# A change to a kernel

A Trainium2 kernel in raw Bass. Each change is traced through the code before it is run; then its result is given, and at the end why.

## The inputs

From the reference program:

~~~python
D_MODEL = 1024
BATCH = 1
SEQ = 512
DEPTH = 2
GRID_W = 64
CTX_LEN = 256
N_EVEN = (DEPTH + 1) // 2
N_ODD = DEPTH // 2
HEAD_DIM = 64
ATTN_HEADS = (D_MODEL // 2) // HEAD_DIM
ATTN_KV_HEADS = ATTN_HEADS // 4
ATTN_GROUP = ATTN_HEADS // ATTN_KV_HEADS
WINDOW = 128
ATTN_BLOCK = 128
ROPE_BASE = 10000.0
HGRN_EXPAND = 128
HGRN_WIDTH = D_MODEL // 2
HGRN_HEADS = HGRN_WIDTH // HGRN_EXPAND
HGRN_DK = HGRN_EXPAND
HGRN_DV = HGRN_EXPAND
CHUNK = 64
RET_HEADS = 4
RET_DK = D_MODEL // RET_HEADS
RET_DV = 2 * RET_DK
RET_BASE = 10000.0
FFN_HIDDEN = -(-8 * D_MODEL // (3 * 256)) * 256
A_Q = ATTN_HEADS * HEAD_DIM
A_KV = ATTN_KV_HEADS * HEAD_DIM
EVEN_PARTS = (('a_q', A_Q), ('a_k', A_KV), ('a_v', A_KV), ('b_q', HGRN_WIDTH), ('b_ff', HGRN_WIDTH),
              ('b_fb', HGRN_WIDTH), ('b_i', HGRN_WIDTH), ('b_g', HGRN_WIDTH))
EVEN_IN = A_Q + 2 * A_KV + 5 * HGRN_WIDTH
EVEN_OUT = A_Q + HGRN_HEADS * HGRN_DV
ODD_OUT = RET_HEADS * RET_DV
EPS = 1e-6
DEPTH_2 = 1
def setup_inputs(seed=0):
    out = dict(first_inputs(seed))
    for name, value in second_inputs(seed + 1).items():
        if name != "x":
            out[name + "_2"] = value
    return out
def setup_inputs(seed=0):
    import zlib
    import numpy as np
    out = dict(_drawn_inputs(seed))
    spreads = {}
    factors = {'norm_g': 4.55,
     'attn_qk_norm_g': 8.0,
     'attn_sink': 8.0,
     'hgrn_out_norm_g': 8.0,
     'hgrn_lb': 8.0,
     'norm_w_2': 7.304,
     'ada_b_2': 8.0,
     'a_log_2': 2.966,
     'dn_norm_w_2': 8.0,
     'final_norm_w_2': 2.786}
    for name, (base, spread) in spreads.items():
        noise = np.random.default_rng([zlib.crc32(name.encode()), seed]).standard_normal(out[name].shape)
        drawn = base * np.exp(spread * noise) if base else spread * noise
        out[name] = jnp.asarray(drawn.astype(out[name].dtype))
    for name, factor in factors.items():
        out[name] = (out[name] * factor).astype(out[name].dtype)
    return out
~~~

## The kernel

This version passes the check below. Parts that the changes do not touch are left out, as marked.

~~~python
from collections import namedtuple
from contextlib import ExitStack
import numpy as np
import concourse.bass as bass
from concourse import mybir
F32 = mybir.dt.float32
F32R = mybir.dt.float32r
U32 = mybir.dt.uint32
ALU = mybir.AluOpType
ACT = mybir.ActivationFunctionType
AX_X = mybir.AxisListType.X
P = 128
D = 1024
DC = D // P
LAT, CTX = 512, 256
TOK = LAT + CTX
# ... lines 17 to 21 left out
GLA_H = 4
DN_H = 8
NEG = -1e30
def constants():
    f = np.float32
# ... lines 27 to 33 stand in the diff
        for i in range(32):
            rot[b + i, b + 32 + i] = -1.0
# ... lines 36 to 69 left out
    first = np.where((k >= P) & (k <= q + P), 0.0, NEG)
# ... lines 71 to 79 left out
    row_of = np.zeros((P, 6, 8), f)
# ... lines 81 to 83 left out
    half = np.arange(P) // 64
    chunk = np.arange(5)
    rows = 2 * chunk[None, :, None] + half[:, None, None] == np.arange(10)[None, None, :]
# ... lines 87 to 151 left out
        self.part = part
        self.at = next(part, None)
# ... lines 154 to 159 left out
def wait(eng, sem, count):
    if not isinstance(count, int) or count > 0:
        eng.wait_ge(sem, count)
# ... lines 163 to 168 left out
    first = min(peel, pairs)
    if pairs - first == 1:
        first = pairs
# ... lines 172 to 179 left out
def program(nc, io):
    plan = []
    for name, n, kc, nt in STREAM:
        src, first = SHARED.get(name, (name, 0))
# ... lines 184 to 187 left out
    with ExitStack() as top:
        def sem(name):
            return top.enter_context(nc.semaphore(name))
        places = {}
        def sb(scope, name, shape, dtype=F32):
            size = -(-int(np.prod(shape[1:])) * 4 // 32) * 32
            at = room.take(size)
            scope.callback(room.give, at, size)
            places[name] = at
            return nc.alloc_sbuf_tensor_at(name, shape, dtype, offset=at)
        def psum(scope, name, shape):
            return scope.enter_context(nc.psum_tensor(name, shape, F32))
        def stage_block():
# ... lines 201 to 207 stand in the diff
        scale_of = sb(top, "scale_of", [P, 2, 2, 2, DC])
        scale_2 = sb(top, "scale_2", [P, DC])
        def cols(name):
            a, b = SMALL[name]
            return small[:, a:b]
        eps_col = cols("eps")
        small_loaded, loaded = sem("vectors_loaded"), sem("inputs_loaded")
# ... lines 215 to 220 left out
        def issue(sp, parity_of, t_expr, src, index, words):
            wait(sp, lo_ready, t_expr - 1)
# ... lines 223 to 431 left out
        def chain(jobs, acc, ahead=False):
# ... lines 433 to 502 left out
            def of_pe(pe):
                for w in tiles:
                    kc, nt = w.kc, w.words // w.kc
                    hi = w_hi[:, w.index % 2, 0:w.words].rearrange("p (k n) -> p k n", k=kc)
                    lo = w_lo[:, w.index % 2, 0:w.words].rearrange("p (k n) -> p k n", k=kc)
# ... lines 508 to 541 left out
        def share_weight_buffers(scope):
# ... lines 543 to 545 left out
            ring.buffers = [sb(scope, f"shared{shared_scopes[0]}_w_{part}", [P, 2, SLOT], F32R) for part in ("hi", "lo")]
            scope.callback(drop)
        shared_scopes = [0]
        ALL = [(0, LAT), (LAT, CTX)]
        ONLY_LAT = [(0, LAT)]
        def feature_units(segs, nt=256):
# ... lines 552 to 558 stand in the diff
            S = norm_sem
            done = {k: norm_done.get(k, 0) for k in S}
            sums = 1 if beside else DC
            def source(scope):
                if home is not None:
                    squares, rstd, total = home
                    if total is None:
                        total = psum(scope, f"norm{n}_total", [P, 2, 512])
                else:
                    squares = sb(scope, f"norm{n}_squares", [P, 2, T])
                    rstd = sb(scope, f"norm{n}_rstd", [P, T])
                    total = psum(scope, f"norm{n}_total", [P, 2, 512])
                scaled = squares
                def of_act(act, behind_squares=None):
                    for landed_sem, count in inputs:
                        act.wait_ge(landed_sem, count)
                    for c in range(0 if beside else DC):
                        if c >= 2:
                            act.wait_ge(S["summed"], done["summed"] + c - 1)
# ... lines 578 to 587 left out
                def root(act):
                    act.wait_ge(S["summed"], done["summed"] + sums)
                    for b, (s, m, _, _) in enumerate(groups):
                        last = nc.scalar.activation(rstd[:, s:s + m], total[:, b, 0:m], ACT.Sqrt, bias=eps_col,
                                                    scale=1.0 / D)
                    last.then_inc(S["root"], 1)
                def take_hi(act, c):
                    if shifts is not None:
                        shifts["act"](act, c)
                    act.wait_ge(S["scaled"], done["scaled"] + c + 1)
                    if shifts is not None:
                        act.wait_ge(shifts["ready"], c // 4 + 1)
                    for s, m, _, b in groups:
# ... lines 601 to 609 stand in the diff
                            nc.tensor.matmul(total[:, b, 0:m], ones[:], rstd[:, s:s + m], start=True, stop=False)
                        pe.wait_ge(S["squares"], done["squares"] + DC)
                        for b, (s, m, _, _) in enumerate(groups):
                            mm = nc.tensor.matmul(total[:, b, 0:m], ones[:], squares[:, (DC - 1) % 2, s:s + m],
                                                  start=False, stop=True)
                        mm.then_inc(S["summed"], 1)
                    for c in range(0 if beside else DC):
                        pe.wait_ge(S["squares"], done["squares"] + c + 1)
                        for b, (s, m, _, _) in enumerate(groups):
# ... lines 619 to 624 stand in the diff
                    if scales is not None:
                        for c in range(scales_ahead):
                            scales(dve, c)
                        for landed_sem, count in inputs:
                            dve.wait_ge(landed_sem, count)
                    dve.wait_ge(S["root"], done["root"] + 1)
                    nc.vector.reciprocal(rstd[:], rstd[:]).then_inc(S["rstd"], 1)
                    dve.wait_ge(S["rstd"], done["rstd"] + 1)
                    def low(c):
                        dve.wait_ge(S["hi"], done["hi"] + c + 1)
# ... lines 635 to 638 left out
                        last.then_inc(S["lo"], 1)
                    for c in range(DC):
                        if c >= 2:
                            dve.wait_ge(S["lo"], done["lo"] + c - 1)
# ... lines 643 to 648 left out
                        last.then_inc(S["scaled"], 1)
# ... lines 650 to 685 left out
        cut_sem = {"hi": sem("cut_hi"), "lo": sem("cut_lo")}
# ... lines 687 to 693 left out
                        nc.scalar.copy(hi[:, bass.ds(c, 1), :], src[:, bass.ds(c, 1), :]).then_inc(cut_sem["hi"], 1)
                def of_dve(dve):
                    with dve.Fori(0, chunks) as c:
                        dve.wait_ge(cut_sem["hi"], c + (base + 1))
                        nc.vector.tensor_tensor(lo[:, bass.ds(c, 1), :], src[:, bass.ds(c, 1), :],
                                                hi[:, bass.ds(c, 1), :].bitcast(F32), ALU.subtract)\
                            .then_inc(cut_sem["lo"], 1)
                return dict(act=of_act, pe=None, dve=of_dve, ready=cut_sem["lo"], first=base)
# ... lines 702 to 727 left out
                            .then_inc(ffn_sem["hi"], 1)
# ... lines 729 to 731 left out
                        wait(dve, ffn_sem["lo"], t + base)
# ... lines 733 to 736 left out
                        dve.wait_ge(ffn_sem["hi"], t + (base + 1))
# ... lines 738 to 740 left out
                            .then_inc(ffn_sem["lo"], 1)
# ... lines 742 to 746 left out
                    return dict(act=None, pe=None, dve=None, ready=ffn_sem["lo"], first=base)
# ... lines 748 to 752 left out
                                sp.wait_ge(ffn_sem["lo"], base + HALF)
# ... lines 754 to 796 left out
        def add_residual(segs, gates, per_tile, loaded=None, sums=None):
# ... lines 798 to 812 left out
        x_ctx = [None]
# ... lines 814 to 834 left out
        def modulation(tiles, conds, buffer, product, again=False):
# ... lines 836 to 872 left out
            def spread(first, count, over, then=None):
                def part(t):
                    return range(first + count * t // over, first + count * (t + 1) // over)
                def of_sp(sp, t):
                    if first == 0 and t == 0:
                        load_conds(sp)
                    for n in part(t):
                        load(sp, n)
                def of_act(act, t):
                    if first == 0 and t == 0:
                        silu_conds(act)
                def of_dve(dve, t):
                    for n in part(t):
                        sum_up(dve, n)
                    dve.wait_ge(mod_summed, sums_before(part(t).stop))
                    if then is not None and t == over - 1:
                        then(dve)
                return dict(sp=of_sp, act=of_act, dve=of_dve)
            def beside(needed, free, then=None, conds_at=None):
# ... lines 892 to 949 left out
            conds_c[0].update(modulation(tiles, conds_c[0]["at"], sb(scope, "mod_slots_c", [P, 2, D]),
                                         side_product[0]))
# ... lines 952 to 963 left out
        def group(layer, which, v, first, tokens):
            return (first, tokens, lambda c: scale_of[:, layer, which, v, c:c + 1],
                    lambda c: mods[:, layer, 24 * which + c, v:v + 1])
# ... lines 967 to 969 left out
        def copy_units(buf, first, per_tile=2, func=ACT.Identity):
# ... lines 971 to 995 left out
        x_lat = sb(first_scope, "x_lat_in", [P, DC, LAT])
        x_ctx[0] = sb(first_scope, "x_ctx_in", [P, DC, CTX])
# ... lines 998 to 1022 left out
        def shift_act(act, c):
            if c < 2:
                half = c
                act.wait_ge(sh["summed"], half + 1)
                nc.scalar.copy(shift_row[:, half, :], p_shift[0:2, :]).then_inc(sh["copied"], 1)
        def shift_dve(dve, c):
            if c % 4 == 0:
                half = c // 4
                dve.wait_ge(sh["turned"], half + 1)
                bias = mod_bias[:, c:c + 4].rearrange("p (c o) -> p c o", o=1).broadcast_to([P, 4, 2])
                nc.vector.tensor_tensor(mods[:, 0, c:c + 4, :], p_shift_t[:, c:c + 4, :], bias, ALU.add).then_inc(sh["ready"], 1)
# ... lines 1034 to 1040 left out
        with stage_block() as block:
            @block.sync
            def _(sp):
                first_mod["load_conds"](sp)
# ... lines 1045 to 1051 stand in the diff
                    first_mod["load"](sp, n)
                shift_load(sp, 0)
# ... lines 1054 to 1063 left out
        hn = {k: sem("headnorm_" + k) for k in ("tables", "squares", "summed", "root", "rstd", "spread", "normed", "rotated",
# ... lines 1065 to 1117 left out
        mixed_0 = sb(mix, "mixed_0", [P, DC, TOK])
# ... lines 1119 to 1122 left out
        bound = sb(gla, "hgrn_bound", [P, 6, GLA_H])
        gla_sem = {k: sem("gla_" + k) for k in ("raw", "sigmoid", "silu")}
# ... lines 1125 to 1131 stand in the diff
            def of_dve(dve, t, u, done, out):
                dve.wait_ge(unit_done, done)
# ... lines 1134 to 1172 left out
        with ExitStack() as scope:
            def beside(name, shape, place):
# ... lines 1175 to 1179 left out
            rows = sb(scope, "head_rows", [10, TOK])
# ... lines 1181 to 1191 left out
            with stage_block() as block:
# ... lines 1193 to 1236 left out
                def _(pe):
# ... lines 1238 to 1246 left out
                    def spread(c):
                        pe.wait_ge(hn["rstd"], 2)
                        if c >= 2:
                            pe.wait_ge(hn["normed"], c - 1)
                        for s, m in SEGS:
                            mm = nc.tensor.matmul(p_spread[:, c % 2, s:s + m], part_of_head[:, c, :], rows[:, s:s + m],
                                                  start=True, stop=True)
                        mm.then_inc(hn["spread"], 1)
# ... lines 1255 to 1270 left out
                def _(dve):
                    more = Woven(beside_heads["dve"](dve))
                    a, b = cols("lb")[:, 0:GLA_H], cols("lb")[:, GLA_H:2 * GLA_H]
                    nc.vector.tensor_tensor(bound[:, 0, :], a, b, ALU.max).then_inc(gs["top"], 1)
                    dve.wait_ge(gs["top"], 1)
                    nc.vector.tensor_tensor(bound[:, 1, :], a, bound[:, 0, :], ALU.subtract)
                    nc.vector.tensor_tensor(bound[:, 2, :], b, bound[:, 0, :], ALU.subtract).then_inc(gs["top"], 1)
                    dve.wait_ge(hn["tables"], 80)
                    def normed(c):
# ... lines 1280 to 1316 left out
        with ExitStack() as scope:
# ... lines 1318 to 1335 left out
            with stage_block() as block:
# ... lines 1337 to 1393 left out
                def _(dve):
# ... lines 1395 to 1415 left out
                    def normalize(n):
                        dve.wait_ge(aw["exp"], n + 1)
                        nc.vector.reciprocal(inverse[:, n % 4:n % 4 + 1], total[:, n % 4:n % 4 + 1])\
                            .then_inc(aw["reciprocal"], 1)
                        dve.wait_ge(aw["reciprocal"], n + 1)
                        keys = row[:, n % 4, 0:keys_of(n // 8)]
                        nc.vector.tensor_scalar(keys, keys, inverse[:, n % 4:n % 4 + 1], None, ALU.mult)\
                            .then_inc(aw["scaled"], 1)
# ... lines 1424 to 1470 left out
        def copy_values(by_head, blocks, first=0, in_order=False):
# ... lines 1472 to 1484 left out
        JOBS = 2 * GLA_H
# ... lines 1486 to 1490 left out
        EO_EARLY = DC - 1
        with ExitStack() as scope:
# ... lines 1493 to 1498 left out
            decay = sb(scope, "hgrn_decay", [P, 2, CH])
# ... lines 1500 to 1505 stand in the diff
            acc1, p_kv = eo_banks[:, early_bank], eo_banks[:, 1 - early_bank]
            p_turned = psum(scope, "hgrn_p_turned", [P, 512])
            p_scores = psum(scope, "hgrn_p_scores", [P, 512])
            p_out = psum(scope, "hgrn_p_out", [P, 2, 512])
# ... lines 1510 to 1514 left out
            def cut_hi(act, c):
                if c == 0:
                    act.wait_ge(unit_done, chained)
                if c >= 4:
                    act.wait_ge(gs["normed"], c - 3)
                nc.scalar.copy(m_hi[:, c, :], mixed_0[:, c, :]).then_inc(cut_sem["hi"], 1)
            def cut_lo(pool, c):
                pool.wait_ge(cut_sem["hi"], c + 1)
                nc.gpsimd.tensor_tensor(m_lo[:, c, :], mixed_0[:, c, :], m_hi[:, c, :].bitcast(F32), ALU.subtract)\
                    .then_inc(cut_sem["lo"], 1)
            def sum_early(pe, u, chunks, of_hi, of_lo):
                w_hi, w_lo = (buf[:, eo_tile % 2, :].rearrange("p (k n) -> p k n", k=DC) for buf in ring.buffers)
                if of_hi:
                    pe.wait_ge(cut_sem["hi"], chunks[-1] + 1)
                    if 0 in chunks:
                        pe.wait_ge(unit_free, chained)
                        if u == 1:
                            pe.wait_ge(gs["states"], JOBS)
                        pe.wait_ge(hi_ready, eo_split + 1)
                        pe.wait_ge(lo_ready, eo_tile + 1)
                if of_lo:
                    pe.wait_ge(cut_sem["lo"], chunks[-1] + 1)
                for k in chunks:
                    for w, x in [(w_hi, m_hi), (w_lo, m_hi)] * of_hi + [(w_hi, m_lo)] * of_lo:
                        for b, (first, m) in enumerate(ALL):
                            nc.tensor.matmul(eo_banks[:, (chained + u) % 2, b, 0:m], w[:, k, u * P:(u + 1) * P],
                                             x[:, k, first:first + m], start=k == 0 and w is w_hi and x is m_hi, stop=False)
# ... lines 1542 to 1564 left out
            def halves(ap):
                return [ap[:, 0:384], ap[:, 384:768]]
            with stage_block() as block:
# ... lines 1568 to 1573 left out
                def _(dve):
# ... lines 1575 to 1601 left out
                    def mask_scores(n):
                        d = n % 2
                        wait(dve, gs["out"], n // 2)
# ... lines 1605 to 1611 left out
                        last.then_inc(gs["masked"], 1)
                    def chain_states(n, first, last):
                        d = n % 2
                        dve.wait_ge(gs["kv"], 2 * n + (1 if first == 0 else 2))
                        for j in range(first, last):
# ... lines 1617 to 1623 left out
                                    .then_inc(gs["link"], 1)
# ... lines 1625 to 1642 stand in the diff
                    dve.wait_ge(gs["bound"], 3)
                    dve.wait_ge(gs["tables"], 32)
                    exponents(0)
                    for x in range(2):
                        nc.vector.memset(scores[x][:], 0.0)
                    nc.vector.memset(p_scores[:], 0.0).then_inc(gs["zeroed"], 1)
# ... lines 1649 to 1651 left out
                    for n in range(JOBS):
# ... lines 1653 to 1670 stand in the diff
                    def logarithm(n):
                        act.wait_ge(gs["f"], n + 1)
                        wait(act, gs["turned"], 2 * (n - 1))
                        nc.scalar.activation(k_end[:, n % 2, :], gate_of(n), ACT.Ln).then_inc(gs["ln"], 1)
                        nc.scalar.activation(gate_of(n), gate_of(n), ACT.Identity, scale=-1.0, bias=1.0)\
                            .then_inc(gs["k"], 1)
                    def exponentials(n):
# ... lines 1678 to 1681 left out
                        wait(act, gs["states"], n - 1)
# ... lines 1683 to 1690 left out
                    def copy_turned(n, half):
                        act.wait_ge(gs["turned"], 2 * n + half + 1)
                        wait(act, gs["kv"], 2 * n)
                        nc.scalar.copy(k_end_tok[:, 3 * half:3 * half + 3, :],
                                       p_turned[:, 0:384].rearrange("p (b n) -> p b n", n=P)).then_inc(gs["turned_read"], 1)
                    def square_out(h):
                        act.wait_ge(gs["out"], h + 1)
                        wait(act, gs["normed"], h)
# ... lines 1699 to 1707 stand in the diff
                    more.upto(begin_of[0] - 20)
                    copy_turned(0, 0)
                    copy_turned(0, 1)
                    for n in range(JOBS):
# ... lines 1712 to 1722 left out
                        if n + 1 < JOBS:
                            more.upto(step_place(n, "turn_a"))
                            copy_turned(n + 1, 0)
                            more.upto(step_place(n, "turn_b"))
# ... lines 1727 to 1734 stand in the diff
                        more.upto(step_place(n, "score"))
# ... lines 1736 to 1743 stand in the diff
                    for n in range(JOBS):
# ... lines 1745 to 1755 left out
                def _(pe):
                    more = Woven(line0["pe"](pe))
                    def turn_keys(n, half):
                        pe.wait_ge(gs["k_scaled"], 2 * n + (1 if half == 0 else 2))
                        wait(pe, gs["turned_read"], 2 * n + half)
# ... lines 1761 to 1764 left out
                    def score(n):
# ... lines 1766 to 1768 left out
                        wait(pe, gs["masked"], n)
# ... lines 1770 to 1778 left out
                    def write_states(n, first, last):
                        d = n % 2
                        values, column = values_of(n)
                        pe.wait_ge(gs["turned_read"], 2 * n + 2)
                        wait(pe, gs["link"], n * LINKS + first)
# ... lines 1784 to 1789 left out
                        mm.then_inc(gs["kv"], 1)
# ... lines 1791 to 1797 stand in the diff
                            def add_scores(e):
# ... lines 1799 to 1801 left out
                            for c in (2 * b, 2 * b + 1):
                                tok = slice(c * 64, c * 64 + 64)
                                for e in range(2):
                                    j = ORDER[e].index(c)
                                    if j:
                                        nc.tensor.matmul(out[:, c % 2 * 64:c % 2 * 64 + 64], state[e][:, j - 1, :],
# ... lines 1808 to 1818 stand in the diff
                    turn_keys(0, 1)
# ... lines 1820 to 1822 left out
                    for n in range(JOBS):
# ... lines 1824 to 1829 stand in the diff
                        if n == JOBS - 1:
# ... lines 1831 to 1842 stand in the diff
                        more.upto(step_place(n, "out"))
# ... lines 1844 to 1860 stand in the diff
        x_ctx[0] = sb(ctx_scope, "x_ctx", [P, DC, CTX])
        x_again = sem("x_loaded_again")
        def ffn_mods(scope):
            made = modulation([(0, m, BOTH) for m in range(32, 40)], sb(scope, "conds_b", [P, 2, D])[:],
                              sb(scope, "mod_slots_b", [P, 2, D]), psum(scope, "mod_product_b", [P, D])[:])
# ... lines 1866 to 1869 left out
        norm_room = ExitStack()
# ... lines 1871 to 1874 left out
        home_b = (nc.alloc_sbuf_tensor_at("norm_b_squares", [P, 2, TOK], F32, offset=room_at),
                  nc.alloc_sbuf_tensor_at("norm_b_rstd", [P, TOK], F32, offset=room_at + 2 * TOK * 4), ffn_banks)
        sums_b = squares_beside(x_all, ALL, home_b)
        with ExitStack() as scope:
            def last_chunk(scope):
                def of_act(act):
                    nc.scalar.copy(m_hi[:, EO_EARLY, :], mixed_0[:, EO_EARLY, :]).then_inc(cut_sem["hi"], 1)
                def of_dve(dve):
                    dve.wait_ge(cut_sem["hi"], DC)
                    nc.vector.tensor_tensor(m_lo[:, EO_EARLY, :], mixed_0[:, EO_EARLY, :], m_hi[:, EO_EARLY, :].bitcast(F32),
                                            ALU.subtract).then_inc(cut_sem["lo"], 1)
                return dict(act=of_act, pe=None, dve=of_dve, ready=cut_sem["lo"], first=0)
# ... lines 1887 to 1909 left out
        with ExitStack() as scope:
# ... lines 1911 to 1917 stand in the diff
                sp.dma_start(conds_c[0]["at"], io["conds"][:, 0:2, :]).then_inc(conds_landed, 16)
            feed_forward(0, f_hi, f_lo, ALL, add_residual(ALL, [gates_of(0, 1, 0), gates_of(0, 1, 1)], 1), norm_b,
                         None, [gates_and_next, rest_of_next], conds_behind_norm, banks=eo_banks)
        norm_room.close()
# ... lines 1922 to 1932 left out
        def x_only(c, s, m):
            return x_lat[:, c, s:s + m]
        with ExitStack() as scope:
            home_d = (sb(scope, "norm_d_squares", [P, 2, LAT]), sb(scope, "norm_d_rstd", [P, LAT]),
# ... lines 1937 to 1943 stand in the diff
                if t < 2:
                    for c in range(4 * t, 4 * t + 4):
                        sums_d["square"](act, c)
                elif t == 2:
                    norm_d["root"](act)
# ... lines 1949 to 2013 left out
        def ret_place(name, shape, at, dtype=F32):
# ... lines 2015 to 2020 left out
        with ExitStack() as scope:
# ... lines 2022 to 2027 left out
            p_scores = psum(scope, "ret_p_scores", [P, 2, 512])
# ... lines 2029 to 2038 left out
                nc.tensor.matmul(p_sum[:], ones[:], rstd[:, h % 2, :], start=True, stop=True).then_inc(rs["summed"], 1)
# ... lines 2040 to 2049 left out
                nc.vector.tensor_tensor(ret_out(h, e), ret_out(h, e), rstd[:, h % 2, :], ALU.mult).then_inc(rs["scaled"], 1)
# ... lines 2051 to 2261 left out
        norm_room = ExitStack()
        home_e = (sb(norm_room, "norm_e_squares", [P, 2, LAT]), sb(norm_room, "norm_e_rstd", [P, LAT]), None)
# ... lines 2264 to 2276 left out
        home_f = (nc.alloc_sbuf_tensor_at("norm_f_squares", [P, 2, LAT], F32, offset=room_at),
                  nc.alloc_sbuf_tensor_at("norm_f_rstd", [P, LAT], F32, offset=room_at + 2 * LAT * 4))
        def sums_of_last():
            made = squares_beside(x_only, ONLY_LAT, home_f)
            made["residual"] = add_residual(ONLY_LAT, [gates_of(1, 1, 0)], 1, None, made)
            return made
# ... lines 2283 to 2289 stand in the diff
        two = ExitStack()
        t_hi = sb(two, "norm_f_hi", [P, DC, LAT], F32R)
        t_lo = sb(two, "norm_f_lo", [P, DC, LAT], F32R)
        NB = LAT // P
        WC = 6
# ... lines 2295 to 2298 left out
        dn = ExitStack()
# ... lines 2300 to 2312 left out
        row_of = sb(dn, "delta_row_of", [P, 6, 8])
# ... lines 2314 to 2326 left out
        banks = [[psum(dn, f"delta_p{a}{b}", [P, LAT]) for b in range(3)] for a in range(2)]
        dc = {k: nc.alloc_semaphore(name="dn_" + k) for k in ("rows", "turned", "columns", "tables", "softplus", "g", "cum",
                                          "ready", "gate", "gate_read")}
        d = {k: nc.alloc_semaphore(name="delta_" + k) for k in (
            "squares", "sums", "roots", "rstd", "unit", "spread", "last", "distances", "exps", "grown", "bg",
            "norms", "turned", "tokens", "grams", "kq", "masked", "lower", "eye", "join", "inverse", "half", "half_read", "step",
            "next", "solved", "solved_read", "seen", "written", "fresh", "stored", "out", "out_read", "y_norms",
# ... lines 2334 to 2340 stand in the diff
                first = SMALL["conv"][0] + 4 * (2 * (pair + 4 * t) + u)
# ... lines 2342 to 2344 left out
                wait(dve, silu_sem, n - 1)
# ... lines 2346 to 2526 left out
                        nc.vector.tensor_copy(last_col[a][:], spread[:, P - 1:LAT:P]).then_inc(d["last"], 1)
# ... lines 2528 to 2615 left out
                            nc.gpsimd.tensor_copy(chunks(m[a][:]), over_chunks(ident[:])).then_inc(d["eye"], 1)
# ... lines 2617 to 2775 left out
        def late_sem(name):
            return last_sem.enter_context(nc.semaphore(name))
# ... lines 2778 to 2782 left out
        def in_arena(name, shape, dtype=F32):
# ... lines 2784 to 2796 left out
        total = sb(two, "dil_total", [P, NB, 2 * WC])
# ... lines 2798 to 2812 left out
        rstd = nc.alloc_sbuf_tensor_at("final_rstd", [P, LAT], F32, offset=places["y_b"] + 2 * LAT * 4)
        acc3 = psum(two, "last_acc", [P, 2, 512])
        fg = psum(two, "last_banks", [P, 6, 512])
        p_scores, p_turned, p_mixed, p_out = (fg[:, 0, :], fg[:, 1, :]), fg[:, 2, :], (fg[:, 3, :], fg[:, 4, :]), fg[:, 5, :]
# ... lines 2817 to 2919 left out
        at = {name: starts[0] for name, starts in line["starts"].items()}
# ... lines 2921 to 3025 left out
                def normalize(j):
                    heads = slice(WC * (j % 2), WC * (j % 2) + WC)
                    dve.wait_ge(dl["mixed"], WC * (j + 1))
                    wait(dve, dl["out"], j - 1)
                    nc.vector.reciprocal(inverse[:, j % 2, :], total[:, j // 2, heads]).then_inc(dl["reciprocal"], 1)
                    dve.wait_ge(dl["reciprocal"], j + 1)
                    nc.vector.tensor_tensor(mixed[:, j % 2, :].rearrange("p (h n) -> p h n", n=64),
                                            p_mixed[j % 2][:, 0:64 * WC].rearrange("p (h n) -> p h n", n=64),
                                            inverse[:, j % 2, :].rearrange("p (h o) -> p h o", o=1).broadcast_to([P, WC, 64]),
                                            ALU.mult).then_inc(dl["normed"], 1)
# ... lines 3036 to 3205 left out
        for half in (0, 1):
# ... lines 3207 to 3227 left out
    io = {k[3:]: nc.dram_tensor(k, a.shape, mybir.dt.from_np(a.dtype), kind="ExternalInput").ap()
          for k, a in arrays.items()}
# ... lines 3230 to 3233 left out
~~~

## The check

Each version is built for the chip and then run in the instruction-level simulator with its race detector on. The run must end, and the outputs must be finite and agree with the reference within bounds. A version can fail by a data race, a semaphore race, a deadlock, NaN or inf, wrong values, a read of memory that it has not written, or a refusal by the build. The simulator fills memory that was never written with NaN and refuses most reads of bytes that still belong to an earlier tile.

## Change 1, to the kernel above

~~~diff
--- before.py
+++ after.py
@@ -27,7 +27,7 @@
     p = np.arange(P)
     out = {}
     out["ident"] = np.eye(P, dtype=f)
-    out["ones"] = np.ones((P, P), f)
+    out["ones"] = np.concatenate([np.ones((P, P), f), np.tile(np.eye(11, dtype=f)[5], (P, 1)), np.zeros((P, 5), f)], axis=1)
     out["ones64"] = np.kron(np.eye(2), np.ones((64, 64))).astype(f)
     rot = np.zeros((P, P), f)
     for b in (0, 64):
@@ -201,7 +201,12 @@
             return nc.Block(no_gpsimd_drain=True)
         small = sb(top, "small", [P, SMALLS])
         ident = sb(top, "ident", [P, P])
-        ones = sb(top, "ones", [P, P])
+        ones_and_row = sb(top, "ones_and_row", [P, P + 16])
+        ones = ones_and_row[:, 0:P]
+        def row_of(r, n):
+            return ones_and_row[:, P + 5 - r:P + 5 - r + n]
+        def from_row(r, n):
+            return ident[0:n, r:r + 1].broadcast_to([n, P])
         stage = sb(top, "stage", [P, 2, SLOT])
         mods = sb(top, "mods", [P, 2, 48, 2])
         ada = sb(top, "ada", [P, 24])
@@ -552,7 +557,8 @@
             return [("F", c, segs) for c in range(0, nt, P)]
         norm_sem = {k: sem("norm_" + k) for k in ("squares", "summed", "root", "rstd", "scaled", "hi", "lo", "added")}
         norms = [0]
-        def norm_split(x_of, groups, hi, lo, inputs=(), scales=None, home=None, shifts=None, scales_ahead=0, beside=False):
+        def norm_split(x_of, groups, hi, lo, inputs=(), scales=None, home=None, shifts=None, scales_ahead=0, beside=False,
+                       hold=None, hold_before=0, hold_behind=0):
             n = norms[0]
             norms[0] += 1
             T = sum(g[1] for g in groups)
@@ -601,9 +607,14 @@
                         last = nc.scalar.activation(hi[:, c, s:s + m], scaled[:, c % 2, s:s + m],
                                                     ACT.Identity, bias=b(c))
                     last.then_inc(S["hi"], 1)
+                def keep_on(times):
+                    for _ in range(times):
+                        unread = total[:, 1, 0:LAT] if hold is None else hold
+                        nc.tensor.matmul(unread, ones[:], x_lat[:, 0, :], start=True, stop=True)
                 def of_pe(pe):
                     for landed_sem, count in inputs:
                         pe.wait_ge(landed_sem, count)
+                    keep_on(hold_before)
                     if beside:
                         pe.wait_ge(S["added"], done["added"] + DC - 2)
                         for b, (s, m, _, _) in enumerate(groups):
@@ -619,6 +630,7 @@
                             mm = nc.tensor.matmul(total[:, b, 0:m], ones[:], squares[:, c % 2, s:s + m],
                                                   start=c == 0, stop=c == DC - 1)
                         mm.then_inc(S["summed"], 1)
+                    keep_on(hold_behind)
                     if shifts is not None:
                         shifts["pe"](pe)
                 def of_dve(dve):
@@ -1045,7 +1057,7 @@
                 sp.dma_start(conds_t[:], io["conds_t"]).then_inc(sh["conds"], 16)
                 first_mod["load"](sp, 0)
                 first_mod["load"](sp, 1)
-                sp.dma_start(ones[:], io["ones"]).then_inc(loaded, 16)
+                sp.dma_start(ones_and_row[:], io["ones"]).then_inc(loaded, 16)
                 sp.dma_start(x_lat[:], io["x"]).then_inc(loaded, 16)
                 sp.dma_start(x_ctx[0][:], io["ctx"]).then_inc(ctx_loaded, 16)
                 for n in range(2, MOD_SLOTS):
@@ -1125,7 +1137,7 @@
         gs = {k: sem("hgrn_" + k) for k in ("tables", "zeroed", "top", "bound_exp", "bound", "f", "ln", "k", "cum", "dist",
                                            "exp", "q_scaled", "k_scaled", "turned", "turned_read", "scores", "masked",
                                            "kv", "link", "exponents_read", "states", "out", "squares", "summed", "root",
-                                           "rstd", "scaled", "normed")}
+                                           "rstd", "spread", "scaled", "normed")}
         WIDE = [("F", c, [(s, 384)]) for c in (0, P) for s in (0, 384)]
         TOKENS = [("T", slice(b * P, (b + 1) * P), 0, 256) for b in range(TOK // P)]
         def forget_unit(h):
@@ -1500,6 +1512,8 @@
             scores = [sb(scope, f"hgrn_scores_{x}", [P, CH, 64]) for x in range(2)]
             k_end_tok = sb(scope, "hgrn_k_end_tok", [P, CH // 2, P])
             rstd = sb(scope, "hgrn_rstd", [P, TOK])
+            ROWS = TOK // P
+            rows = rstd[0:ROWS, 384:512]
             tri64 = sb(scope, "tri64", [P, 2, 64])
             warm = sb(scope, "hgrn_warm", [P, JOBS])
             early_bank = ring.unit % 2
@@ -1625,18 +1639,15 @@
                             dve.wait_ge(gs["link"], n * LINKS + j + 1)
                         if last == LINKS:
                             nc.vector.engine_nop().then_inc(gs["states"], 1)
-                    def normalize(h):
-                        dve.wait_ge(gs["root"], 2 * h + 2)
-                        for half in range(2):
-                            part = halves(rstd)[half]
-                            nc.vector.reciprocal(part, part).then_inc(gs["rstd"], 1)
-                        for half in range(2):
-                            part = halves(rstd)[half]
-                            dve.wait_ge(gs["rstd"], 2 * h + half + 1)
-                            last = nc.vector.scalar_tensor_tensor(part, p_out[:, half, 0:384], cols("hgrn_g"), part,
-                                                                  ALU.mult, ALU.mult)
-                        last.then_inc(gs["scaled"], 1)
-                        dve.wait_ge(gs["scaled"], h + 1)
+                    def invert(h):
+                        dve.wait_ge(gs["root"], h + 1)
+                        nc.vector.reciprocal(rows, rows).then_inc(gs["rstd"], 1)
+                    def scale_out(h, half, spread_in):
+                        dve.wait_ge(gs["spread"], 2 * h + half + 1)
+                        nc.vector.scalar_tensor_tensor(halves(rstd)[half], p_out[:, half, 0:384], cols("hgrn_g"),
+                                                       spread_in[:, 0:384], ALU.mult, ALU.mult).then_inc(gs["scaled"], 1)
+                    def gate_out(h):
+                        dve.wait_ge(gs["scaled"], 2 * h + 2)
                         dve.wait_ge(gla_sem["silu"], 2 * h + 2)
                         nc.vector.tensor_tensor(mixed_0[:, 4 + h, :], mixed_0[:, 4 + h, :], rstd[:], ALU.mult)\
                             .then_inc(gs["normed"], 1)
@@ -1653,18 +1664,27 @@
                         more.upto(begin_of[n])
                         if n + 1 < JOBS:
                             exponents(n + 1)
+                        with_norm = n % 2 == 1 and n >= 3
+                        if with_norm:
+                            invert(n // 2 - 1)
                         mask_scores(n)
                         more.upto(step_place(n, "states"))
                         chain_states(n, 0, 8)
+                        if with_norm:
+                            scale_out(n // 2 - 1, 0, p_turned)
                         more.upto(step_place(n, "states_2"))
                         chain_states(n, 8, LINKS)
                         if n % 2 == 1 and n >= 3:
-                            normalize(n // 2 - 1)
+                            scale_out(n // 2 - 1, 1, p_turned)
+                            gate_out(n // 2 - 1)
                         if n + 1 < JOBS:
                             more.upto(step_place(n, "score"))
                             scale_queries(n + 1)
                     more.rest()
-                    normalize(GLA_H - 1)
+                    invert(GLA_H - 1)
+                    scale_out(GLA_H - 1, 0, p_turned)
+                    scale_out(GLA_H - 1, 1, p_scores)
+                    gate_out(GLA_H - 1)
                 @block.scalar
                 def _(act):
                     more = Woven(line0["act"](act))
@@ -1699,9 +1719,9 @@
                         for half in range(2):
                             last = nc.scalar.activation(halves(rstd)[half], p_out[:, half, 0:384], ACT.Square)
                         last.then_inc(gs["squares"], 1)
-                    def root(h, half):
-                        act.wait_ge(gs["summed"], 2 * h + half + 1)
-                        nc.scalar.activation(halves(rstd)[half], p_turned[:, 0:384], ACT.Sqrt, bias=eps_col,
+                    def root(h):
+                        act.wait_ge(gs["summed"], h + 1)
+                        nc.scalar.activation(rows, p_turned[0:ROWS, 384:512], ACT.Sqrt, bias=eps_col[0:ROWS],
                                              scale=1.0 / P).then_inc(gs["root"], 1)
                     logarithm(0)
                     exponentials(0)
@@ -1727,8 +1747,7 @@
                             copy_turned(n + 1, 1)
                         if n and n % 2 == 0:
                             more.upto(step_place(n, "out"))
-                            root(n // 2 - 1, 0)
-                            root(n // 2 - 1, 1)
+                            root(n // 2 - 1)
                         if n == JOBS - 2:
                             cut_hi(act, 4)
                             cut_hi(act, 5)
@@ -1736,8 +1755,7 @@
                     more.rest()
                     cut_hi(act, 6)
                     square_out(GLA_H - 1)
-                    root(GLA_H - 1, 0)
-                    root(GLA_H - 1, 1)
+                    root(GLA_H - 1)
                 @block.gpsimd
                 def _(pool):
                     more = Woven(line0["pool"](pool))
@@ -1791,7 +1809,7 @@
                     def sum_out(h):
                         pe.wait_ge(gs["masked"], 2 * h + 2)
                         pe.wait_ge(gs["states"], 2 * h + 2)
-                        wait(pe, gs["scaled"], h)
+                        wait(pe, gs["scaled"], 2 * h)
                         values, column = values_of(2 * h)
                         for b in range(TOK // P):
                             out = p_out[:, b // 3, (b % 3) * P:(b % 3) * P + P]
@@ -1808,11 +1826,19 @@
                                                          sums_of(2 * h + e)[:, tok], start=False, stop=False)
                             mm = add_scores(1)
                         mm.then_inc(gs["out"], 1)
-                    def sum_squares(h, half):
+                    def sum_squares(h):
                         pe.wait_ge(gs["squares"], h + 1)
-                        wait(pe, gs["root"], 2 * h + half)
-                        nc.tensor.matmul(p_turned[:, 0:384], ones[:], halves(rstd)[half], start=True, stop=True)\
-                            .then_inc(gs["summed"], 1)
+                        wait(pe, gs["root"], h)
+                        for r in range(ROWS):
+                            mm = nc.tensor.matmul(p_turned[0:ROWS, 384:512], row_of(r, ROWS), rstd[:, r * P:r * P + P],
+                                                  start=r == 0, stop=r == ROWS - 1)
+                        mm.then_inc(gs["summed"], 1)
+                    def spread(h, half, spread_out):
+                        pe.wait_ge(gs["rstd"], h + 1)
+                        for b in range(3):
+                            mm = nc.tensor.matmul(spread_out[:, b * P:b * P + P], from_row(3 * half + b, ROWS), rows,
+                                                  start=True, stop=True)
+                        mm.then_inc(gs["spread"], 1)
                     more.upto(begin_of[0] - 16)
                     turn_keys(0, 0)
                     more.upto(begin_of[0] - 8)
@@ -1824,6 +1850,10 @@
                         more.upto(step_place(n, "states"))
                         write_states(n, 0, 8)
                         more.upto(step_place(n, "states_2"))
+                        with_norm = n % 2 == 1 and n >= 3
+                        if with_norm:
+                            pe.wait_ge(gs["turned_read"], 2 * n + 2)
+                            spread(n // 2 - 1, 0, p_turned)
                         if n == JOBS - 2:
                             more.rest()
                             sum_early(pe, 0, range(4), True, False)
@@ -1831,12 +1861,15 @@
                             sum_early(pe, 0, range(4, 6), True, False)
                             sum_early(pe, 0, range(4), False, True)
                         write_states(n, 8, LINKS)
+                        if with_norm:
+                            pe.wait_ge(gs["scaled"], 2 * (n // 2) - 1)
+                            spread(n // 2 - 1, 1, p_turned)
                         if n == JOBS - 1:
                             sum_early(pe, 0, range(4, 6), False, True)
                             sum_early(pe, 1, range(6), True, True)
                         if n + 1 < JOBS:
                             more.upto(step_place(n, "turn_a"))
-                            wait(pe, gs["root"], 2 * ((n + 1) // 2) - 2)
+                            wait(pe, gs["scaled"], 2 * ((n - 1) // 2))
                             turn_keys(n + 1, 0)
                             more.upto(step_place(n, "turn_b"))
                             turn_keys(n + 1, 1)
@@ -1844,17 +1877,18 @@
                         if n % 2 == 1:
                             sum_out(n // 2)
                         elif n:
-                            pe.wait_ge(gs["turned_read"], 2 * n + 4)
-                            sum_squares(n // 2 - 1, 0)
-                            sum_squares(n // 2 - 1, 1)
+                            sum_squares(n // 2 - 1)
                         if n + 1 < JOBS:
                             more.upto(step_place(n, "score"))
                             score(n + 1)
                     more.rest()
-                    sum_squares(GLA_H - 1, 0)
-                    sum_squares(GLA_H - 1, 1)
-                    for u in range(2):
-                        sum_early(pe, u, range(6, EO_EARLY), True, True)
+                    sum_squares(GLA_H - 1)
+                    sum_early(pe, 0, range(6, EO_EARLY), True, True)
+                    pe.wait_ge(gs["scaled"], 2 * (GLA_H - 1))
+                    pe.wait_ge(gs["masked"], JOBS)
+                    spread(GLA_H - 1, 0, p_turned)
+                    spread(GLA_H - 1, 1, p_scores)
+                    sum_early(pe, 1, range(6, EO_EARLY), True, True)
         gla.close()
         normed_scope.close()
         x_lat = sb(top, "x_lat", [P, DC, LAT])
@@ -1911,7 +1945,8 @@
             f_hi = sb(scope, "norm_b_hi", [P, DC, TOK], F32R)
             f_lo = sb(scope, "norm_b_lo", [P, DC, TOK], F32R)
             norm_b = norm_split(x_all, [group(0, 1, 0, 0, LAT), group(0, 1, 1, LAT, CTX)], f_hi, f_lo,
-                                home=home_b, beside=True)
+                                home=home_b, beside=True, hold=psum(norm_room, "norm_b_unread", [P, 512])[:],
+                                hold_before=2, hold_behind=9)
             conds_c[0] = dict(at=nc.alloc_sbuf_tensor_at("conds_c", [P, 2, D], F32, offset=room_at)[:])
             def conds_behind_norm(sp):
                 sp.wait_ge(norm_sem["lo"], norm_done["lo"])
@@ -1937,7 +1972,8 @@
                       psum(scope, "norm_d_total", [P, 1, 512]))
             c_hi = sb(scope, "norm_c_hi", [P, DC, CTX], F32R)
             c_lo = sb(scope, "norm_c_lo", [P, DC, CTX], F32R)
-            norm_c = norm_split(lambda c, s, m: x_ctx[0][:, c, s:s + m], [group(1, 0, 1, 0, CTX)], c_hi, c_lo)
+            norm_c = norm_split(lambda c, s, m: x_ctx[0][:, c, s:s + m], [group(1, 0, 1, 0, CTX)], c_hi, c_lo,
+                                hold_before=3, hold_behind=4)
             sums_d = squares_beside(x_only, ONLY_LAT, home_d)
             norm_d = norm_split(x_only, [group(1, 0, 0, 0, LAT)], n1_hi, n1_lo, home=home_d, beside=True)(scope)
             def norm_d_act(act, t):
@@ -2283,7 +2319,8 @@
         with ExitStack() as scope:
             f_hi = sb(scope, "norm_e_hi", [P, DC, LAT], F32R)
             f_lo = sb(scope, "norm_e_lo", [P, DC, LAT], F32R)
-            norm_e = norm_split(x_only, [group(1, 1, 0, 0, LAT)], f_hi, f_lo, home=home_e, beside=True)
+            norm_e = norm_split(x_only, [group(1, 1, 0, 0, LAT)], f_hi, f_lo, home=home_e, beside=True,
+                                hold_behind=8)
             feed_forward(1, f_hi, f_lo, ONLY_LAT, add_residual(ONLY_LAT, [gates_of(1, 1, 0)], 1), norm_e, block_2,
                          sums=sums_of_last())
         norm_room.close()
@@ -2334,7 +2371,8 @@
             "y_scaled", "y_done")}
         norm_f = norm_split(
             x_only, [(0, LAT, lambda c: scale_2[:, c:c + 1], lambda c: ada[:, c:c + 1])], t_hi, t_lo,
-            home=(*home_f, banks[0][0][:].rearrange("p (o n) -> p o n", o=1)), beside=True)(dn)
+            home=(*home_f, banks[0][0][:].rearrange("p (o n) -> p o n", o=1)), beside=True, hold=banks[0][1][:],
+            hold_behind=6)(dn)
         def conv_unit(pair):
             def evac(dve, t, u, done, out):
                 n = 6 * pair + 2 * t + u
~~~

### Trace

1. Hunks in order.
- `io["ones"]` becomes [128, 144]: 128 ones, an 11-wide row with its 1 at index 5, and 5 zeros.
- SBUF `ones_and_row` replaces `ones`; `row_of` and `from_row` are added.
- `norm_split` gains `hold`, `hold_before`, `hold_behind`, and `keep_on` on PE. The load of ones is widened.
- `gs` gains "spread". `rows = rstd[0:6, 384:512]`.
- DVE: `normalize` splits into `invert`, `scale_out`, `gate_out`, placed at odd n >= 3 and in the tail.
- ACT: one `root(h)` on [6, 128].
- PE: `sum_out` waits scaled 2h. `sum_squares` writes `p_turned[0:6, 384:512]`. `spread` is added. The `turned_read` wait of 2n+4 goes, and the `turn_keys` guard changes.
- The tail spreads into `p_turned` and `p_scores`.
- `norm_b`, `norm_c`, `norm_e` and `norm_f` get hold matmuls; `norm_b` takes a new PSUM tile.

2. Selector shapes. `row_of(r, 6)` is columns 133-r to 138-r. For r=0 column 133 holds the 1, at index 0. For r=3 the slice is 130..135, with the 1 at index 3. For r=5 it is 128..133, with the 1 at index 5. Six matmuls with start at r=0 and stop at r=5 leave the column sum of block r in row r. The unselected rows add zero. The host width 128+11+5=144 equals the SBUF width. The numbers are right.

3. Spreading. `from_row(r, 6)` is `ident[0:6, r:r+1]` broadcast to [6, 128], so out[m, n] = rows[r, n]. Halves use r=0..2 and 3..5, matching tokens 0..383 and 384..767. Both operands start at partition 0, and the output is 128 columns in one bank. The later `row_of = sb(dn, ...)` rebinds the name only after the HGRN block has been traced. The earlier `rows` is likewise used by a block already traced.

4. Do `rows` and the squares overlap harmfully? `root(h)` waits summed h+1, which the last of six reads signals, so the overwrite of `rstd[0:6, 384:512]` follows. `invert` waits root h+1, and `spread` waits rstd h+1. `scale_out(h, 0)` writes columns 0..383, clear of rows. `scale_out(h, 1)` writes 384..767 after spread 2h+2, so PE has finished reading rows. `gate_out` waits scaled 2h+2, and the next `square_out` waits normed h+1.

5. Counts at n=3, h=0: spread(0,0) gives spread 1, scale_out gives scaled 1. PE waits `2 * (n // 2) - 1` = 1, then spread(0,1); scaled becomes 2. At n=5, h=1 the wait is 3; at n=7 it is 5. `turn_keys(n+1)` waits `2 * ((n - 1) // 2)`: n=3 gives 2, n=4 gives 2, n=5 gives 4. That covers the DVE read of `p_turned`. `sum_out(h)` waits 2h: `sum_out(1)` at n=3 waits 2, so `p_out` has been read. These agree.

6. Tail. `sum_squares(3)` waits squares 4 and root 3. ACT's `cut_hi(6)` waits normed 3, met by `gate_out(2)` at n=7, so `sum_early(0, 6)` does not depend on the tail spread. `spread(3, 0)` waits scaled 6 and rstd 4. `p_scores` is guarded by masked 8. `scale_out(3, 1, p_scores)` waits spread 8. No cycle here.

7. Can the DVE placement deadlock? At n=3 DVE blocks in `scale_out(0, 0)` before `more.upto(step_place(n, "states_2"))`, while PE issues `spread` after its own `more.upto` of the same place. If PE's woven units between "states" and "states_2" needed an evacuation that DVE holds in that span, both would stop. The unit lengths and places are in left-out lines, so this remains open. Without `more` the order closes: write_states(3, 0, 8), then DVE links 0..7, with spread(0,0) needing only rstd 1.

8. The removed wait. `pe.wait_ge(gs["turned_read"], 2 * n + 4)` stood before `sum_squares`. Take n=2. PE runs turn_keys(3,0), then turn_keys(3,1), the latter after turned_read 7. It then runs woven work, then `sum_squares(0)`. ACT runs copy_turned(3,1), which waits turned 8, reads `p_turned[:, 0:384]` and raises turned_read to 8. The old wait was for exactly 8.

9. What still orders the two? `sum_squares(0)` waits squares 1 and `wait(pe, gs["root"], 0)`, which is nothing. The call site of the loop's `square_out` is left out; it can only lie before "turn_a" or in an unseen line ahead of the copies, since everything printed from `if n + 1 < JOBS` to the cuts contains no such call. Squares 1 therefore precedes copy_turned(3,1) on ACT's queue and says nothing of its completion. At n=4, root 1 was met long before; at n=6, root 2 likewise. The next wait on turned_read 2n+4 is in write_states(n+1), after the sum. So PE's write is unordered with ACT's read.

10. Do they touch the same memory? The byte columns differ: 384..511 against 0..383. But `p_turned` is [P, 512] float32, one 2 KiB bank, and partitions 0..5 lie in quadrant 0, which the copy also reads. The Trainium skill's PSUM page states that a TensorE write and a ScalarE access to one bank and one 32-partition quadrant at once collide even at disjoint columns, and that nothing arbitrates. The disjoint columns close the data overlap but not the bank conflict. The copy starts when turn_keys(3,1) completes, exactly as PE moves on. Only the woven matmuls before "out" could delay PE, and no printed wait among them follows the copy.

11. The other users of that bank. `root(h)` reads 384..511. PE's next write there, spread(h,0), waits rstd after root. DVE's half 0 read is followed by spread 1 only after scaled. `spread(h, 0)` waits turned_read 2n+2. Only the `sum_squares` place is bare.

12. Holds. `norm_c` and `norm_e` have one group, so bank 1 of their `total` is unused. `norm_b` has two groups and a separate `norm_b_unread` bank. Whether eight banks suffice depends on `ffn_banks` and `side_product`, whose lines are left out. `norm_f` uses `banks[0][1]` before the delta stage. `x_lat[:, 0, :]` is [128, 512], legal as a moving operand. Its writers are in earlier stages as far as printed; `norm_b`'s two early holds come before the "added" wait, with the stage boundary's lines left out.

13. Weighing. Arithmetic and counts hold. The nearest fault is the unordered PE write against ACT's copy in one bank and quadrant at n=2, 4 and 6. It is met before the possible stall of step 7, which starts at n=3. The doubt is whether timing or unseen woven waits separate them. The forecast is a bank conflict reported as a race.

Verdict before the run: it fails with a data race (chance of passing: 42 in 100).

### Result

The version was refused by the build.

~~~text
AssertionError: scalar_tensor_tensor: in0 and in1 cannot both be in PSUM; an instruction reads at most one non-scalar input from PSUM (copy one to SBUF first)
  line 3269, in kernel: program(nc, io)
  line 1587, in program: @block.vector
  line 1674, in _: scale_out(n // 2 - 1, 0, p_turned)
  line 1647, in scale_out: nc.vector.scalar_tensor_tensor(halves(rstd)[half], p_out[:, half, 0:384], cols("hgrn_g"),
~~~

## Trying a fix

The build stops at line 1647, `scale_out`, called at line 1674: both non-scalar inputs of its `scalar_tensor_tensor`, `p_out` and `spread_in` (`p_turned` or `p_scores`), are in PSUM. The old `normalize` read `p_out` with `rstd` in SBUF; the changed line swaps `rstd` for the spread bank. The tail calls share the slip. One input must first land in SBUF, with a completed copy before its use. `halves(rstd)[half]` is free once `spread` reaches 2h+half+1, so it needs no new room. Counting both copies on `gs["rstd"]` gives three increments per h; the PE wait becomes 3h+1. Separately, trace steps 8 to 10 hold: `sum_squares` lost its `turned_read` wait of 2n+4, leaving one bank open to two engines. That line returns.

~~~diff
--- before.py
+++ after.py
@@ -1645,6 +1645,9 @@
                     def scale_out(h, half, spread_in):
                         dve.wait_ge(gs["spread"], 2 * h + half + 1)
-                        nc.vector.scalar_tensor_tensor(halves(rstd)[half], p_out[:, half, 0:384], cols("hgrn_g"),
-                                                       spread_in[:, 0:384], ALU.mult, ALU.mult).then_inc(gs["scaled"], 1)
+                        part = halves(rstd)[half]
+                        nc.vector.tensor_copy(part, spread_in[:, 0:384]).then_inc(gs["rstd"], 1)
+                        dve.wait_ge(gs["rstd"], 3 * h + half + 2)
+                        nc.vector.scalar_tensor_tensor(part, p_out[:, half, 0:384], cols("hgrn_g"), part,
+                                                       ALU.mult, ALU.mult).then_inc(gs["scaled"], 1)
                     def gate_out(h):
                         dve.wait_ge(gs["scaled"], 2 * h + 2)
@@ -1835,5 +1838,5 @@
                         mm.then_inc(gs["summed"], 1)
                     def spread(h, half, spread_out):
-                        pe.wait_ge(gs["rstd"], h + 1)
+                        pe.wait_ge(gs["rstd"], 3 * h + 1)
                         for b in range(3):
                             mm = nc.tensor.matmul(spread_out[:, b * P:b * P + P], from_row(3 * half + b, ROWS), rows,
@@ -1878,4 +1881,5 @@
                             sum_out(n // 2)
                         elif n:
+                            pe.wait_ge(gs["turned_read"], 2 * n + 4)
                             sum_squares(n // 2 - 1)
                         if n + 1 < JOBS:
~~~

Each multiply now reads one PSUM input. For h the `rstd` counts are 3h+1 from `invert`, then 3h+2 and 3h+3 from the copies. The second copy follows `spread` 2h+2, so `rows` has been read. The restored wait needs only copies that ACT issues before `root`. Remaining risks are faults the build had not reached: PSUM room for `norm_b_unread`, left-out users of `ones`, and the possible stall of step 7. A pass is more likely than not. Chance of passing: 77 in 100.

The patched version deadlocked.

~~~text
DeadlockException: Deadlock detected!
simulate(): machine quiescent with 14 timeline(s) still parked — deadlock:
  Core 0: ACT waits for PE, PE waits for ACT.
  The program has branches, so an instruction said to be still to come may never run.
  Core 0: ACT is stuck at I-4061 (EventSemaphore, just before kernel.py:1717): hgrn_turned (Sem171) is 12 and must be >= 13. PE I-5170 (Matmult, kernel.py:1784) would add 1, but comes 31 instructions after I-5134, where PE is stuck; 3 more instructions would add to it.
  Core 0: PE is stuck at I-5134 (Matmult, kernel.py:533): unit_read (Sem107) is 60 and must be >= 61. ACT I-6274 (Activation, kernel.py:736) would add 1, but comes 109 instructions after I-4061, where ACT is stuck; 249 more instructions would add to it.
  Core 0: PL is stuck at I-4172 (EventSemaphore, just before kernel.py:1771): hgrn_k (Sem165) is
~~~

### A second try, on top of the first

The first fault is gone: the build accepts `scale_out`. A deadlock it hid now shows, the one trace step 7 left open. ACT waits in `copy_turned(6, 0)`, so `hgrn_turned` must be 2*6+0+1 = 13; PE would add it in `turn_keys(6, 0)`, at n=5. PE is stuck before that in a woven matmul, wanting `unit_read` 61. The named ACT increment is far later, so DVE likely owes it. The message is cut before DVE. At n=5 DVE likely waits in `scale_out(1, 0)` for `spread` 3, before its `states_2` units, while PE issues `spread(1, 0)` only after its own. The repair must leave no woven unit before that spread. Moving it directly behind `write_states(n, 0, 8)` does so; DVE's order can stay.

~~~diff
--- before.py
+++ after.py
@@ -1853,9 +1853,9 @@
                         more.upto(step_place(n, "states"))
                         write_states(n, 0, 8)
-                        more.upto(step_place(n, "states_2"))
                         with_norm = n % 2 == 1 and n >= 3
                         if with_norm:
                             pe.wait_ge(gs["turned_read"], 2 * n + 2)
                             spread(n // 2 - 1, 0, p_turned)
+                        more.upto(step_place(n, "states_2"))
                         if n == JOBS - 2:
                             more.rest()
~~~

The moved spread needs `turned_read` 2n+2, which `write_states` already waited for, and `rstd` 3h+1, which `invert` raises before `chain_states`. DVE can then finish `scale_out(h, 0)` and reach the units PE needs. The second half has no woven unit between `write_states(n, 8, LINKS)` and its spread. The remaining risk is a fault in the tail or in the later hold matmuls, and the part of the message that is cut. Chance of passing: 80 in 100.

The patched version passed the check.

The run confirms that the patched version builds and ends without deadlock; it was not run on a chip. The patch cures both faults, at the price of one more DVE copy per half and a first spread ahead of PE's `states_2` units. That DVE owed `unit_read` is a guess at left-out lines. "The repair must" is too strong: moving DVE's first `scale_out` behind its own `states_2` units would likely do. No run tested the restored `turned_read` wait alone.

## Why change 1 failed

The deciding rule is the build's own, and the Trainium skill's PSUM page agrees: a VectorE instruction takes at most one tensor input from PSUM, pointer scalars not counted. Before the change, `part`, a half of the SBUF tensor `rstd`, was the second input.

The second rule is one of order. If two engines share a list of woven units, neither may wait before its units for something that the other issues only behind the same units, where the other cannot get through those units without the work that the first still holds back. Whether they need that work is decided in left-out lines; the same placement got past n=3.

On a chip. The build refuses this version, so no program exists and nothing reaches a chip.

The trace in hindsight. The counts in steps 4 to 6 hold, but these steps miss the first fault. They follow the `scale_out` calls through their semaphores and bank reuse, and step 5 even notes that DVE reads `p_turned` and that `p_out` "has been read". No step lists where the operands of that one instruction live.

Step 7 named the placement that the second run bears out, and rightly left it open. It put the start of the possible stall at n=3; the run got past n=3 and stopped at n=5. Step 13 then ranked the stall behind the bank conflict because it would be met later, which says nothing of which of the two is real.

Steps 8 to 11 named the dropped `pe.wait_ge(gs["turned_read"], 2 * n + 4)` before `sum_squares`. The patched version has that wait again, and no run went past the build without it, so the suspicion is neither proven nor refuted by a run. Step 13 ranked it first, though any refusal by the build comes before every race, so its "nearest fault" and the verdict of a data race are false.

To carry over. When a change feeds a VectorE instruction from a matmul result instead of an SBUF copy, write down the memory of each tensor input: at most one may be in PSUM, pointer scalars not counted. Do this before tracing semaphores. Then see that the instruction that meets a new wait does not stand behind woven units that need work which the waiting engine issues only after that wait.
